# A change to a kernel

A Trainium2 kernel in Tile. Each change is traced through the code before it is run; then its result is given, and at the end why.

## The inputs

From the reference program:

~~~python
D_MODEL = 1024
BATCH = 1
SEQ = 1024
DEPTH = 1
DEC_BATCH = 8
DEC_SEQ = 4
PAST_LEN = 256
PAGE_SIZE = 128
MIX_W = D_MODEL
ML_W = MIX_W // 2
ML_HEADS = 4
ML_HD = ML_W // ML_HEADS
ML_CHUNK = 64
NSA_W = MIX_W - ML_W
NSA_HEADS = 8
NSA_HD = NSA_W // NSA_HEADS
KV_HEADS = 2
Q_PER_KV = NSA_HEADS // KV_HEADS
KV_W = KV_HEADS * NSA_HD
CMP_BLOCK = 32
CMP_STRIDE = 16
CMP_HIDDEN = 256
SEL_BLOCK = 64
N_SELECT = 16
WINDOW = 512
Q_BLOCK = 128
NUM_BUCKETS = 32
REL_MAX_DIST = 128
D_FF = 4 * D_MODEL
ALPHA = (2 * DEPTH) ** 0.25
BETA = (8 * DEPTH) ** -0.25
LN_EPS = 1e-5
NEG = -1e30
FORCE = 1e9
IN_SIZES = (ML_W, ML_W, ML_W, ML_W, ML_HEADS, ML_HEADS, NSA_W, KV_W, KV_W, KV_W, KV_W, KV_W, KV_W, 3 * NSA_HEADS)
N_IN = sum(IN_SIZES)
kernel_name = 'hymba_mlstm_nsa_deepnorm_step'
~~~

The reference program's inputs, by name, type and shape:

~~~text
x_prompt: float32 [1, 1024, 1024]
x_sample: float32 [8, 4, 1024]
cache_cmp_kv: float32 [1, 20, 128, 2, 2, 64]
cache_slc_kv: float32 [1, 20, 128, 2, 2, 64]
cache_win_kv: float32 [1, 8, 256, 2, 2, 64]
state_mlstm_C: float32 [1, 8, 4, 128, 128]
state_mlstm_n: float32 [1, 8, 4, 128]
state_mlstm_m: float32 [1, 8, 4]
page_table: int32 [8, 2]
c_prompt: float32 [1, 1024]
c_sample: float32 [8, 1024]
w_ada: float32 [1, 1024, 6144]
b_ada: float32 [1, 6144]
w_in: float32 [1, 1024, 3360]
b_gate: float32 [1, 8]
ml_norm_g: float32 [1, 512]
cmp_pe: float32 [1, 2, 32, 64]
cmp_w1: float32 [1, 2, 2048, 256]
cmp_w2: float32 [1, 2, 256, 64]
rel_bias: float32 [32, 8]
w_out: float32 [1, 1024, 1024]
ln_g: float32 [1, 2, 1024]
ln_b: float32 [1, 2, 1024]
w_up: float32 [1, 1024, 4096]
w_down: float32 [1, 4096, 1024]
~~~

## The kernel

This version passes the check below. Parts that the changes do not touch are left out, as marked.

~~~python
import math
from contextlib import ExitStack
import numpy as np
import concourse.bass as bass
import concourse.tile as tile
from concourse import mybir
from concourse.masks import make_identity
F32 = mybir.dt.float32
F32R = mybir.dt.float32r
I32 = mybir.dt.int32
AF = mybir.ActivationFunctionType
ALU = mybir.AluOpType
AX = mybir.AxisListType
PSUM = bass.MemoryType.PSUM
DRAM = bass.MemoryType.DRAM
T = 1056
CH = ((0, 384), (384, 384), (768, 288))
TT = [(i * 128, 128) for i in range(8)] + [(1024, 32)]
BIG = 1e30
ALPHA = 2.0 ** 0.25
# ... lines 21 to 23 left out
def split(nc, hi, lo, src):
    nc.scalar.copy(hi, src)
    nc.vector.tensor_tensor(out=lo, in0=src, in1=hi.bitcast(F32), op=ALU.subtract)
def body(tc, io, dbg=None):
    with ExitStack() as top:
        _body(tc, tc.nc, top, io, dbg or {})
def _body(tc, nc, top, io, dbg):
    PE, ACT, DVE, POOL, SP = nc.tensor, nc.scalar, nc.vector, nc.gpsimd, nc.sync
    def pool(name, stack, bufs=1, space=None, side=None):
        kw = {}
        if space is not None:
            kw["space"] = space
        if side is not None:
            kw["side"] = side
        if space is not DRAM:
            kw["reuse_waits"] = "tile"
        return stack.enter_context(tc.tile_pool(name=name, bufs=bufs, **kw))
    def mk(p, shape, dt, tag, bufs=None, name=None):
        kw = {} if bufs is None else {"bufs": bufs}
        return p.tile(list(shape), dt, tag=tag, name=name or tag, **kw)
    cp = pool("const", top)
    dr = pool("scratch", top, space=DRAM)
    psw = pool("psw", top, space=PSUM)
    rs_ = ExitStack()
    wp = pool("wst", rs_, side="right")
    early = ExitStack()
    ce = pool("early", early)
    def wtile(name="w"):
        return mk(psw, [128, 512], F32, "w", bufs=2, name=name)
    def v4(x, t=4):
        return x.rearrange("p (b t) -> p b t", t=t)
    def bc(x, n):
        return x.unsqueeze(2).broadcast_to([x.shape[0], x.shape[1], n])
    pt_sb = mk(ce, [1, 16], I32, "pt_sb")
    SP.dma_start(pt_sb, io["page_table"])
    ident = mk(cp, [128, 128], F32, "ident")
    make_identity(nc, ident)
    ones = mk(ce, [128, 128], F32, "ones")
    DVE.memset(ones, 1.0)
    nhalf = mk(cp, [128, 16], F32, "nhalf")
    POOL.memset(nhalf, -0.5)
    cst = mk(ce, [128, C_N], F32, "cst")
    ut = cst[:, C_UT:C_UT + 128]
    wm = cst[:, C_WM:C_WM + 128]
    def rstd_of(dst, var, eps):
        DVE.tensor_scalar(dst, var, eps, None, op0=ALU.add)
        POOL.tensor_tensor(dst, dst, nhalf[:var.shape[0], :var.shape[1]], op=ALU.pow)
    d_q = mk(dr, [128, 4, T], F32, "d_q")
# ... lines 72 to 79 stand in the diff
    d_sg = mk(dr, [32, 24], F32, "d_sg")
    adaT = mk(cp, [128, 12, 4, 9], F32, "adaT")
    ada = adaT.rearrange("p (m a) c i -> p m (a c) i", m=6)
    badaT = mk(ce, [128, 48], F32, "badaT")
    sil = mk(ce, [128, 8, 32], F32, "sil")
    cT = mk(ce, [128, 8, 9], F32, "cT")
    cth = mk(ce, [128, 8, 9], F32, "cth")
    SP.dma_start(cT, io["cT"])
    DVE.memset(sil, 0.0)
    ACT.activation(cth, cT, AF.Tanh, scale=0.5)
    DVE.tensor_scalar(cth, cth, 0.5, 0.5, op0=ALU.mult, op1=ALU.add)
    DVE.tensor_tensor(out=sil[:, :, 0:9], in0=cth, in1=cT, op=ALU.mult)
    def ada_part(G, c0, nc_, wpool, wbufs, pp, ps, ptile):
# ... lines 93 to 99 left out
        sb = mk(pp, [128, n], F32, "adasb", bufs=1, name=f"adasb{G}{c0}")
        ACT.copy(sb, ps[:, 0:n])
        for cc in range(nc_):
            PE.transpose(ptile[:, 128 * cc:128 * cc + 128], sb[:, 128 * cc:128 * cc + 128], ident)
        v = ptile[:, 0:n].rearrange("p (c j i) -> p j c i", c=nc_, j=4)
        for j in range(4):
            jt = 4 * G + j
            DVE.tensor_tensor(out=adaT[:, jt, c0:c0 + nc_], in0=v[:, j, :, 0:9],
                              in1=bc(badaT[:, 4 * jt + c0:4 * jt + c0 + nc_], 9), op=ALU.add)
    sc1p = mk(ce, [128, 8, 9], F32, "sc1p")
    sc2p = mk(cp, [128, 8, 9], F32, "sc2p")
    g1a = mk(cp, [128, 8, 9], F32, "g1a")
    g2a = mk(cp, [128, 8, 9], F32, "g2a")
# ... lines 113 to 119 left out
    def gelu2(u, x):
        DVE.tensor_tensor(out=u, in0=x, in1=x, op=ALU.mult)
        DVE.tensor_scalar(u, u, 0.044715, 1.0, op0=ALU.mult, op1=ALU.add)
        DVE.tensor_tensor(out=u, in0=u, in1=x, op=ALU.mult)
        ACT.activation(u, u, AF.Tanh, scale=GC)
        DVE.scalar_tensor_tensor(out=x, in0=u, scalar=1.0, in1=x, op0=ALU.add, op1=ALU.mult)
# ... lines 126 to 138 left out
    xs = ExitStack()
    up_ = pool("u", xs, side="right")
    uh = mk(up_, [128, 8, T], F32R, "uh")
    ul = mk(up_, [128, 8, T], F32R, "ul")
    sA = ExitStack()
    pA = pool("pA", sA, side="right")
    s0 = ExitStack()
# ... lines 146 to 149 left out
    def load_w1(s, hf):
        w1[s, hf] = mk(p0, [128, 8, 256], F32, "w1", bufs=3, name=f"w1{s}{hf}")
        SP.dma_start(w1[s, hf], io["cmp_w1"][:, s, 8 * hf:8 * hf + 8])
# ... lines 153 to 169 left out
    for hf in range(2):
        cs = slice(2 * hf, 2 * hf + 2)
        pa = mk(ps0, [128, 512], F32, "ada", bufs=1, name=f"ada0{hf}")
        pt = mk(ps0, [128, 512], F32, "adat", bufs=1, name=f"adat0{hf}")
# ... lines 174 to 176 left out
        for c, (t0, n) in enumerate(CH):
# ... lines 178 to 180 left out
            if hf == 0 and c == 0:
                for k in (0, 4):
                    st = mk(p0, [128, 2, 2, 384], F32, "xk", bufs=3, name=f"wa{k}")
# ... lines 184 to 186 left out
            np_ = min(n, 1024 - t0)
# ... lines 188 to 217 left out
    for i, (t0, m) in enumerate(TT):
        ps = wtile(f"pA{i}") if i % 2 else mk(ps0, [128, 512], F32, "a", bufs=2, name=f"pA{i}")
# ... lines 220 to 246 left out
    def weights(src, name, sp=None):
        st = mk(sp or wp, [128, 1024], F32, "wst", bufs=2 if sp else 1, name="wst")
        SP.dma_start(st, src)
        h = mk(wp, [128, 8, 128], F32R, "wh", bufs=2, name=name + "h")
        l = mk(wp, [128, 8, 128], F32R, "wl", bufs=2, name=name + "l")
        split(nc, h, l, st.rearrange("p (k c) -> p k c", k=8))
        return h, l
    def mm24_steps(ps, w, xh, xl, t0, n):
        for i, (a, b) in enumerate(((w[0], xh), (w[0], xl), (w[1], xh))):
            for k in range(8):
                PE.matmul(ps[:, 0:n], lhsT=a[:, k, :], rhs=b[:, k, t0:t0 + n],
                          start=(i == 0 and k == 0), stop=(i == 2 and k == 7))
                if k % 4 == 3:
                    yield 4 * n / 2400, 0.0
    def mm24(*a):
        for _ in mm24_steps(*a):
            pass
    def proj(mt, evac):
        w = weights(io["w_t"][mt], f"wt{mt}_")
        for c, (t0, n) in enumerate(CH):
# ... lines 267 to 291 left out
    DVE.tensor_scalar(sg, sg, 0.5, 0.5, op0=ALU.mult, op1=ALU.add)
# ... lines 293 to 298 left out
    gv = gn.rearrange("p c k -> p k c")
    DVE.tensor_tensor(out=ga, in0=gv[:, 0:4, :], in1=bc(bg[:, 0:4], 9), op=ALU.add)
    DVE.tensor_tensor(out=fa, in0=gv[:, 4:8, :], in1=bc(bg[:, 4:8], 9), op=ALU.add)
# ... lines 302 to 304 left out
    DVE.scalar_tensor_tensor(out=fa, in0=fa, scalar=0.0, in1=f2, op0=ALU.min, op1=ALU.subtract)
# ... lines 306 to 316 left out
    DVE.tensor_tensor_scan(out=gr[:, 0], data0=ones[0:32], data1=ig[:, 1], initial=0.0, op0=ALU.mult, op1=ALU.add)
    DVE.tensor_tensor(out=gr[:, 1], in0=ig[:, 0], in1=gr[:, 0], op=ALU.subtract)
    DVE.tensor_tensor_scan(out=gr[:, 2], data0=ones[0:32], data1=gr[:, 1], initial=-3e38, op0=ALU.mult, op1=ALU.max)
    pe2 = btile("pe2")
    PE.transpose(pe2[0:1, 0:32], gr[:, 2, 127:128], ident[0:32, 0:32])
    PE.transpose(pe2[0:1, 32:64], gr[:, 0, 127:128], ident[0:32, 0:32])
# ... lines 323 to 325 left out
    for h in range(4):
        DVE.tensor_tensor_scan(out=er[:, 2, 8 * h:8 * h + 8], data0=er[:, 0, 8 * h:8 * h + 8],
                               data1=er[:, 1, 8 * h:8 * h + 8], initial=0.0, op0=ALU.max, op1=ALU.add)
    m3 = v4(er[:, 3], 8)
    m2 = v4(er[:, 2], 8)
# ... lines 331 to 339 left out
    DVE.tensor_tensor(out=gr[:, 3], in0=gr[:, 0], in1=gr[:, 2], op=ALU.add)
# ... lines 341 to 347 left out
    for j, r in enumerate((1, 6, 7)):
        PE.transpose(pgc[:, 32 * j:32 * j + 32], gr[:, r], ident[0:32, 0:32])
    DVE.tensor_copy(gcol, pgc[:, 0:96].rearrange("p (j x) -> p j x", j=3))
    DVE.tensor_scalar(mlg, mlg, 0.5, None, op0=ALU.mult)
    def nsa_tile(mt):
        def evac(ps, c, t0, n):
            rw = mk(pB, [128, 384], F32, "rw", bufs=3, name=f"rw{mt}_{c}")
# ... lines 355 to 362 left out
        for _ in proj(mt, evac):
            pass
    hid = mk(pB, [128, 2, 2, 2, 64], F32, "hid")
    def cmp_prompt(s):
# ... lines 367 to 369 left out
        POOL.memset(cT_[:, :, 1023:1040], 0.0)
        for g in range(2):
            for hf in range(2):
                SP.dma_start(cT_[64 * hf:64 * hf + 64, g, 0:1024 - hf], d_ck[s, 64 * g:64 * g + 64, hf:1024])
# ... lines 374 to 381 left out
        if s == 0:
            POOL.memset(kcP, 0.0)
# ... lines 384 to 388 left out
    sA.close()
    if "stopB" in dbg:
        return
    KSC = 128.0 ** -0.5
    d_gt1 = d_gt.rearrange("a (h c) t -> a h (c t)", h=4)
    mps = {}
    def mtile(name):
        return mk(mps["p"], [128, 512], F32, "m", bufs=1, name=name)
    def tile_A(tag, name):
        return mk(pm, [128, T], F32, tag, bufs=1, name=name)
    LATP, DEN_TOTAL, FILL = 8.0, 185.0, 22.0
    def ada_unit(G, c0):
# ... lines 401 to 406 stand in the diff
            yield from proj(20 + h, lambda ps, c, t0, n: ACT.copy(vT[:, t0:t0 + n], ps[:, 0:n]))
            vn = mk(pm, [128, 8, 129], F32, "vn", bufs=1, name=f"vn{h}")
            POOL.memset(vn[:, :, 128:129], 1.0)
            for q4 in range(2):
                pk = mtile(f"pvt{h}{q4}")
                for c in range(4):
                    o = 512 * q4 + 128 * c
                    PE.transpose(pk[:, 128 * c:128 * c + 128], vT[:, o:o + 128], ident)
                DVE.tensor_copy(vn[:, 4 * q4:4 * q4 + 4, 0:128], pk.rearrange("p (c d) -> p c d", c=4))
            pk = mtile(f"pvs{h}")
            PE.transpose(pk[0:32, 0:128], vT[:, 1024:T], ident)
            DVE.tensor_copy(vS[:, h, 0:128], pk[0:32, 0:128])
            DVE.memset(vS[:, h, 128:129], 1.0)
            yield 1.0, 2.5
            ada_unit(1 + h // 2, 2 * (h % 2))
            yield 1.9, 2.5
            kT = tile_A("b", f"kT{h}")
            yield from proj(4 + h, lambda ps, c, t0, n: ACT.mul(kT[:, t0:t0 + n], ps[:, 0:n], KSC))
            POOL.tensor_copy(kS[:, h], kT[:, 1024:T])
            kw = mk(pm, [128, 8, 128], F32, "kw", bufs=1, name=f"kw{h}")
            for q4 in range(2):
                pk = mtile(f"pk{h}{q4}")
                for c in range(4):
                    o = 512 * q4 + 128 * c
                    PE.transpose(pk[:, 128 * c:128 * c + 128], kT[:, o:o + 128], ident)
                DVE.tensor_tensor(out=kw[:, 4 * q4:4 * q4 + 4], in0=pk.rearrange("p (c d) -> p c d", c=4),
                                  in1=bc(gcol[:, 1, 8 * h + 4 * q4:8 * h + 4 * q4 + 4], 128), op=ALU.mult)
# ... lines 434 to 438 left out
            POOL.tensor_copy(cd, qd[:, :, 127])
            POOL.tensor_tensor(dT, dT, ut.unsqueeze(1).broadcast_to([128, 8, 128]), op=ALU.add)
            for c in range(8):
                ACT.activation(dT[:, c], dT[:, c], AF.Exp, bias=gcol[:, 0, 8 * h + c:8 * h + c + 1])
            yield 1.0, 2.5
            Cs = mk(pm, [128, 8, 129], F32, "Cs", bufs=1, name=f"Cs{h}")
            for c0, nn in ((0, 3), (3, 3), (6, 2)):
                pu = mtile(f"pu{h}{c0}")
                for j in range(nn):
# ... lines 448 to 452 left out
                    else:
                        DVE.scalar_tensor_tensor(out=Cs[:, c], in0=Cs[:, c - 1], scalar=cd[:, c:c + 1], in1=pc,
                                                 op0=ALU.mult, op1=ALU.add)
            SP.dma_start(io["o_Cp"][:, h, :], Cs[:, 7])
            yield 1.8, 2.5
            ada_unit(1 + h // 2, 2 * (h % 2) + 1)
            yield 1.9, 2.5
            qT = tile_A("a", f"qT{h}")
            yield from proj(h, lambda ps, c, t0, n: ACT.copy(qT[:, t0:t0 + n], ps[:, 0:n]))
            POOL.tensor_copy(qS[:, h], qT[:, 1024:T])
            POOL.tensor_tensor(qd, qd, qT[:, 0:1024].rearrange("p (c t) -> p c t", c=8), op=ALU.mult)
            for q4 in range(2):
                pss = mtile(f"pss{h}{q4}")
                for c in range(4):
                    o = 128 * (4 * q4 + c)
                    PE.matmul(pss[:, 128 * c:128 * c + 128], lhsT=kT[:, o:o + 128], rhs=qT[:, o:o + 128], start=True, stop=True)
                DVE.tensor_tensor(out=dT[:, 4 * q4:4 * q4 + 4], in0=pss.rearrange("p (c t) -> p c t", c=4),
                                  in1=dT[:, 4 * q4:4 * q4 + 4], op=ALU.mult)
            yield 1.8, 2.5
# ... lines 472 to 476 left out
            for c0, nn in ((0, 3), (3, 3), (6, 2)):
                pn = mtile(f"pn{h}{c0}")
                for j in range(nn):
                    c = c0 + j
                    PE.matmul(pn[:, 129 * j:129 * j + 129], lhsT=dT[:, c], rhs=vn[:, c], start=True, stop=(c == 0))
                    if c:
                        PE.matmul(pn[:, 129 * j:129 * j + 129], lhsT=qd[:, c], rhs=Cs[:, c - 1], start=False, stop=True)
                pv = pn[:, 0:129 * nn].rearrange("p (c d) -> p c d", d=129)
# ... lines 485 to 488 left out
                DVE.tensor_tensor(out=hs[:, c0:c0 + nn], in0=pv[:, :, 0:128], in1=bc(dd, 128), op=ALU.mult)
                for j in range(nn):
                    DVE.bn_stats(st6[:, c0 + j], hs[:, c0 + j])
                    DVE.bn_aggr(mv[:, c0 + j], st6[:, c0 + j])
                yield 1.2, 2.5
            rstd_of(rs, mv[:, :, 1], EPS)
            for c in range(8):
                DVE.tensor_scalar(hs[:, c], hs[:, c], mv[:, c, 0:1], rs[:, c:c + 1], op0=ALU.subtract, op1=ALU.mult)
            og = tile_A("c", f"og{h}")
            yield from proj(8 + h, lambda ps, c, t0, n: ACT.activation(og[:, t0:t0 + n], ps[:, 0:n], AF.Tanh, scale=0.5))
            DVE.tensor_scalar(og, og, 1.0, mlg[:, h:h + 1], op0=ALU.add, op1=ALU.mult)
            POOL.tensor_copy(oS[:, h], og[:, 1024:T])
            for q4 in range(2):
                ph = mtile(f"ph{h}{q4}")
                for c in range(4):
# ... lines 504 to 511 stand in the diff
            n = int(np.prod(shape[1:]))
            t = tile_A(tag, name) if tag in "abc" else mk(pm, [128, 8, 129] if tag in ("vn", "Cs") else [128, 8, 128], F32, tag, bufs=1, name=name)
            flat = t if tag in "abc" else t.rearrange("p a b -> p (a b)")
            return flat[0:shape[0], 0:n].rearrange("p (a b) -> p a b", a=shape[1]) if len(shape) == 3 else flat[0:shape[0], 0:n]
        sp = {}
        def small(shape, name):
            return mk(pm, shape, F32, "s_" + name, bufs=1, name="s_" + name)
        St = [big(t, [128, 8, 129], f"St{h}") for h, t in enumerate(("a", "b", "vn", "Cs"))]
        for h in range(4):
            SP.dma_start(St[h], io["state"][h])
        s4 = big("qd", [4, 4, 128], "s4")
        DVE.tensor_copy(s4, bc(ident[0:4, 0:4], 128))
# ... lines 524 to 527 left out
        for j in range(2):
            PE.transpose(pr[0:4, 32 * j:32 * j + 32], gS[:, 4 * j:4 * j + 4], ident[0:32, 0:32])
# ... lines 530 to 532 left out
        DVE.tensor_tensor_scan(out=R[:, 2], data0=sm, data1=R[:, 1], initial=0.0, op0=ALU.mult, op1=ALU.add)
        DVE.tensor_tensor(out=R[:, 3], in0=R[:, 0], in1=R[:, 2], op=ALU.subtract)
        DVE.tensor_tensor_scan(out=R[:, 4], data0=sa, data1=R[:, 3], initial=0.0, op0=ALU.add, op1=ALU.max)
        DVE.tensor_tensor(out=v4(R[:, 4]), in0=v4(R[:, 4]), in1=bc(m0, 4), op=ALU.max)
        DVE.tensor_tensor(out=R[:, 5], in0=R[:, 2], in1=R[:, 4], op=ALU.add)
        DVE.tensor_scalar(R[:, 6], R[:, 4], -1.0, None, op0=ALU.mult)
        SP.dma_start(io["o_ms"], v4(R[:, 5])[:, :, 3])
        DVE.tensor_tensor(out=v4(E[:, 0]), in0=v4(R[:, 6]), in1=bc(m0, 4), op=ALU.add)
        DVE.tensor_tensor(out=v4(E[:, 1]), in0=v4(R[:, 3]), in1=bc(v4(R[:, 4])[:, :, 3], 4), op=ALU.subtract)
        DVE.tensor_scalar(E[:, 2], R[:, 5], -1.0, None, op0=ALU.mult)
        ACT.activation(E[:, 0:3], E[:, 0:3], AF.Exp)
        DVE.tensor_copy(E[:, 3, 0:8], v4(E[:, 0])[:, :, 3])
        yield 0.3, 4.0
# ... lines 546 to 549 left out
        PE.transpose(pb[0:32, 160:164], E[:, 1], ident[0:4, 0:4])
        X = small([4, 4, 32], "X")
        DVE.tensor_tensor(out=X, in0=s4[:, :, 0:32], in1=E[:, 2].unsqueeze(1).broadcast_to([4, 4, 32]), op=ALU.mult)
# ... lines 553 to 555 left out
        cdb = v4(cw[:, 0:32], 8)
# ... lines 557 to 562 left out
        POOL.memset(qdm, 0.0)
        POOL.memset(qx, 0.0)
        for h in range(4):
            DVE.tensor_tensor(out=v4(QDM[h], 36)[:, :, 0:4], in0=v4(pb[:, 32 * h:32 * h + 32]), in1=v4(qS[:, h]), op=ALU.mult)
# ... lines 567 to 572 left out
        DVE.tensor_tensor(out=WS, in0=pd[0:32, 0:128].rearrange("p (h t) -> p h t", h=4),
                          in1=cst[0:32, C_DS:C_DS + 32].unsqueeze(1).broadcast_to([32, 4, 32]), op=ALU.add)
        ACT.activation(WS, WS, AF.Exp)
        DVE.tensor_tensor(out=WS, in0=pd[0:32, 128:256].rearrange("p (h t) -> p h t", h=4), in1=WS, op=ALU.mult)
        yield 2.0, 4.0
        pn = mtile("pnS")
        for b in range(8):
            for h in range(4):
                PE.matmul(pn[32 * h:32 * h + 32, 0:129], lhsT=QDM[h][:, 32 * b:32 * b + 32], rhs=St[h][:, b],
                          start=(b == 0), stop=False, tile_position=(0, 32 * h))
        for h in range(4):
            PE.matmul(pn[32 * h:32 * h + 32, 0:129], lhsT=WS[:, h], rhs=vS[:, h], start=False, stop=True,
                      tile_position=(0, 32 * h))
        ACT.activation(dS, pn[:, 128:129], AF.Abs)
        DVE.tensor_tensor(out=dS, in0=dS, in1=emS, op=ALU.max)
        DVE.reciprocal(dS, dS)
        hS = small([128, 128], "hS")
        DVE.tensor_scalar(hS, pn[:, 0:128], dS, None, op0=ALU.mult)
        s6 = small([128, 9], "s6")
        DVE.bn_stats(s6[:, 0:6], hS)
        DVE.bn_aggr(s6[:, 6:8], s6[:, 0:6])
        rstd_of(s6[:, 8:9], s6[:, 7:8], EPS)
        DVE.tensor_scalar(hS, hS, s6[:, 6:7], s6[:, 8:9], op0=ALU.subtract, op1=ALU.mult)
        yield 4.4, 4.0
        pt = mtile("ptS")
# ... lines 598 to 604 stand in the diff
        kwS = big("dT", [32, 4, 128], "kwS")
        DVE.tensor_tensor(out=kwS, in0=pk[0:32].rearrange("p (h d) -> p h d", h=4), in1=bc(weS, 128), op=ALU.mult)
        yield 1.0, 4.0
        for h in range(4):
            vm = big("c", [32, 8, 129], f"vm{h}")
            POOL.tensor_tensor(vm, vS[:, h].unsqueeze(1).broadcast_to([32, 8, 129]), bc(cst[0:32, C_VM:C_VM + 8], 129), op=ALU.mult)
            POOL.tensor_tensor(St[h], St[h], bc(cdb[:, h], 129), op=ALU.mult)
            for b0, nb in ((0, 3), (3, 3), (6, 2)):
                pc = mtile(f"pc{h}{b0}")
                PE.matmul(pc[:, 0:129 * nb], lhsT=kwS[:, h], rhs=vm[:, b0:b0 + nb], start=True, stop=True)
                DVE.tensor_tensor(out=St[h][:, b0:b0 + nb], in0=pc[:, 0:129 * nb].rearrange("p (b d) -> p b d", b=nb),
                                  in1=St[h][:, b0:b0 + nb], op=ALU.add)
            SP.dma_start(io["o_Cs"][h], St[h])
            yield 1.8, 4.0
    dense = mlstm_steps()
    def run_dense(cost):
        while cost > 0:
            cost -= next(dense, (1e9, 0))[0]
    s2 = ExitStack()
    pS = pool("pS", s2, side="right")
# ... lines 625 to 629 left out
    for g in range(2):
        for e in range(2):
            SP.dma_start(qr[64 * g:64 * g + 64, e::2], d_q[64 * e:64 * e + 64, 2 * g:2 * g + 2, 1024:T])
    kn = mk(pS, [128, 2, 32], F32, "kn")
    SP.dma_start(kn, d_k[:, :, 1024:T].rearrange("j p t -> p j t"))
# ... lines 635 to 642 left out
    SP.dma_start(vN, d_v[:, 1024:T, :].rearrange("j t d -> t j d"))
    QF = mk(pS, [128, 8, 2, 4, 4], F32, "QF")
    POOL.memset(QF, 0.0)
# ... lines 646 to 658 left out
    for h in range(2):
        bd = cst[:, C_BD + 8 * h:C_BD + 8 * h + 8]
        DVE.tensor_tensor(out=TM[:, h], in0=NB[:, 128:132].unsqueeze(1).broadcast_to([128, 8, 4]), in1=bc(bd, 4), op=ALU.add)
        DVE.tensor_tensor(out=CM[:, h], in0=c16.unsqueeze(1).broadcast_to([128, 8, 16]), in1=bc(bd, 16), op=ALU.add)
    mN = mk(pS, [128, 4, 32], F32, "mN")
    SP.dma_start(io["o_win"], io["win_raw"][:, 4:256, :])
    def ttr(out, S, bias, init, acc):
        DVE.tensor_tensor_reduce(out=out, in0=S, in1=bias, scale=1.0, scalar=init,
                                 op0=ALU.add, op1=ALU.min, accum_out=acc)
    for h in range(2):
# ... lines 669 to 690 left out
        for j in range(2):
            o, p = 512 * j, 288 * j
            DVE.tensor_scalar(P[:, p:p + 128], S[:, o:o + 128], 0.0, None, op0=ALU.add, op1=ALU.min, accum_out=mn[:, 3:4])
            ttr(P[:, p + 128:p + 256], S[:, o + 128:o + 256], NB[:, 0:128], mn[:, 3:4], mn[:, 4:5])
            ttr(P[:, p + 256:p + 288], S[:, o + 256:o + 288], TM[:, h].rearrange("p b n -> p (b n)"), mn[:, 4:5], mn[:, 1 + j:2 + j])
        for j, (o, n) in enumerate(((576, 128), (0, 288), (288, 288))):
            ACT.activation(P[:, o:o + n], P[:, o:o + n], AF.Exp, bias=mn[:, j:j + 1], scale=-1.0, accum_out=l[:, j:j + 1])
        DVE.reciprocal(l, l)
        DVE.tensor_tensor(out=l, in0=l, in1=gS2[:, h], op=ALU.mult)
        for j, (o, n) in enumerate(((576, 128), (0, 288), (288, 288))):
            DVE.tensor_scalar(P[:, o:o + n], P[:, o:o + n], l[:, j:j + 1], None, op0=ALU.mult)
        PT = mk(pS, [128, 7, 128], F32, "PTs", bufs=1, name=f"PTs{h}")
        pt = xtile(f"ptS{h}")
        for x, o in enumerate((0, 128, 288, 416)):
            PE.transpose(pt[:, 128 * x:128 * x + 128], P[:, o:o + 128], ident)
        ACT.copy(PT[:, 0:4], pt.rearrange("p (x q) -> p x q", x=4))
        pt = xtile(f"ptT{h}")
        PE.transpose(pt[:, 0:128], P[:, 576:704], ident)
        for j in range(2):
            PE.transpose(pt[0:32, 128 + 128 * j:256 + 128 * j], P[:, 288 * j + 256:288 * j + 288], ident)
        ACT.copy(PT[:, 4], pt[:, 0:128])
        DVE.tensor_copy(PT[0:32, 5:7], pt[0:32, 128:384].rearrange("p (x q) -> p x q", x=2))
        ov = xtile(f"oS{h}")[:, 0:128]
        PE.matmul(ov, lhsT=vcS.rearrange("p g d -> p (g d)"), rhs=PT[:, 4], start=True, stop=False)
        for j in range(2):
            for b in range(4):
                for x in range(2):
                    PE.matmul(ov[:, 32 * b:32 * b + 32], lhsT=SV[:, j, b, x], rhs=PT[:, 2 * j + x, 32 * b:32 * b + 32],
                              start=False, stop=False)
        for j in range(2):
            PE.matmul(ov, lhsT=vN[:, j], rhs=PT[0:32, 5 + j], start=False, stop=(j == 1))
        for g in range(2):
            rw_ = slice(64 * g, 64 * g + 64)
            (DVE.tensor_copy if g else ACT.copy)(
                mN[rw_].rearrange("p r (b t) -> p b r t", t=4)[:, 4 * h:4 * h + 4],
# ... lines 726 to 732 stand in the diff
    cmp_prompt(1)
    run_dense(FILL)
    s2.close()
    sB.close()
    s3 = ExitStack()
    pat = pool("pat", s3)
    psa = pool("psa", s3, space=PSUM)
    mps["p"] = psa
    WMX = mk(pat, [128, 384], F32, "WMX")
    POOL.memset(WMX[:, 128:384], 0.0)
    POOL.tensor_copy(WMX[:, 0:128], wm)
    zer = mk(pat, [128, 1], F32, "zer")
    POOL.memset(zer, 0.0)
    def attention_kv(g):
# ... lines 747 to 749 left out
        POOL.memset(CB[:, :, 0:47], 0.0)
        POOL.memset(CB[:, :, 63:120], BIG)
        POOL.tensor_copy(CB[:, :, 47:63], NT[:, :, 15:256:16])
        V = mk(pat, [128, 2, 8, 64], F32, "V", bufs=1, name=f"V{g}")
        K = []
        for j in range(2):
            K.append(mk(pat, [128, 1024], F32R, f"K{j}", bufs=1, name=f"K{g}{j}"))
            SP.dma_start(V[:, j], d_v[j, 0:1024, 64 * g:64 * g + 64].rearrange("(b p) d -> p b d", p=128))
        for hb in range(2):
            for j in range(2):
                kr = mk(pat, [128, 512], F32, "qr", bufs=2, name=f"kr{g}{j}{hb}")
                for hf in range(2):
                    SP.dma_start(kr[64 * hf:64 * hf + 64], d_k[j, 64 * g:64 * g + 64, 512 * hb:512 * hb + 512])
# ... lines 763 to 766 left out
    def q_prep(g, qb):
        t0 = 128 * qb
        q0 = mk(pat, [128, 4, 128], F32, "qr", bufs=2, name=f"qr{g}{qb}")
        for hf in range(2):
            for e in range(2):
                SP.dma_start(q0[64 * hf:64 * hf + 64, e::2], d_q[64 * e:64 * e + 64, 2 * g:2 * g + 2, t0:t0 + 128])
        QH = mk(pat, [128, 4, 128], F32R, "QH", bufs=2, name=f"QH{g}{qb}")
        QL = mk(pat, [128, 4, 128], F32R, "QL", bufs=2, name=f"QL{g}{qb}")
        split(nc, QH, QL, q0)
        return q0, QH, QL
    CUT = {640: 384, 768: 512, 896: 512, 1024: 512}
    def score_steps(g, qb, r, kvd, qd):
        NT, CB, V, K = kvd
        q0, QH, QL = qd
        nb, k0w, head = qb + 1, max(0, qb - 4), 4 * g + r
        nsel, nwin = 128 * nb, 128 * (nb - k0w)
        nw = 256 if nb > 1 else 128
        P = mk(pat, [128, 1728], F32, "P", bufs=NP, name=f"P{head}_{qb}")
        mn = mk(pat, [128, 8], F32, "mn", bufs=4, name=f"mn{head}_{qb}")
        l = mk(pat, [128, 3], F32, "l", bufs=4, name=f"l{head}_{qb}")
        for br in (1, 2):
# ... lines 788 to 793 left out
            for c0, w in parts:
                last = c0 + w == n
                S = mk(psa, [128, 512], F32, "S", bufs=NS, name=f"S{head}_{qb}_{br}_{c0}")
                for i, Q in enumerate((QH, QL)):
# ... lines 798 to 807 left out
                if last:
                    ttr(P[:, o + n - nw:o + n], S[:, far:w], NT[:, r, 256 - nw:256], init, mn[:, br:br + 1])
                    if br == 2:
                        ttr(P[:, 1664:1728], S[:, w:w + 64], CB[:, r, 56 - 8 * qb:120 - 8 * qb], 3e38, mn[:, 0:1])
# ... lines 812 to 815 left out
                    if br == 2:
                        DVE.reciprocal(l, l)
                        DVE.tensor_tensor(out=l, in0=l, in1=sg[:, qb, 3 * head:3 * head + 3], op=ALU.mult)
                        DVE.tensor_scalar(P[:, 0:nsel], P[:, 0:nsel], l[:, 1:2], None, op0=ALU.mult)
                        POOL.tensor_scalar(P[:, 1024:1024 + nwin], P[:, 1024:1024 + nwin], l[:, 2:3], 1.0, op0=ALU.mult, op1=ALU.mult)
                        POOL.tensor_scalar(P[:, 1664:1728], P[:, 1664:1728], l[:, 0:1], 1.0, op0=ALU.mult, op1=ALU.mult)
                yield cost, P
    def blocks_of(g, qb, kvd):
        V, k0w = kvd[2], max(0, qb - 4)
        b = [(128 * x, 128, V[:, 0, x]) for x in range(qb + 1)]
        b += [(1024 + 128 * x, 128, V[:, 1, k0w + x]) for x in range(qb + 1 - k0w)]
        return b + [(1664, 64, vcP[:, g])]
    def turn(name, P, bl, e):
        pt = mk(psa, [128, 512], F32, "pt", bufs=2, name=f"pt{name}")
        p = mk(pat, [128, 4, 128], F32, "PT", bufs=4, name=f"PT{name}")
        for x, (o, w, _) in enumerate(bl):
            PE.transpose(pt[0:w, 128 * x:128 * x + 128], P[:, o:o + w], ident)
        nf = sum(b[1] == 128 for b in bl)
        if nf:
            (ACT.copy if e == 0 else DVE.tensor_copy)(p[:, 0:nf], pt[:, 0:128 * nf].rearrange("p (x q) -> p x q", q=128))
        if nf < len(bl):
            DVE.tensor_copy(p[0:64, nf], pt[0:64, 128 * nf:128 * nf + 128])
        return p
    NS, NP = 2, 3
    L_S, L_P, L_T = 1.6, LATP, 1.6
    heads = [(g, qb, r) for g in range(2) for qb in range(8) for r in range(4)]
    kv, qd_, acc_o, Pt, pready = {}, {}, {}, {}, {}
    now = [0.0]
    def score_queue():
        for i, (g, qb, r) in enumerate(heads):
            yield "need", i
            if (g, qb) not in qd_:
                if g not in kv:
                    kv[g] = attention_kv(g)
                qd_[g, qb] = q_prep(g, qb)
                yield "wait", 4.0
            for cost, P in score_steps(g, qb, r, kv[g], qd_[g, qb]):
                Pt[i] = P
                yield "cost", cost
            pready[i] = now[0] + L_P
    def pair_queue():
        for i in range(0, 64, 2):
            g, qb, r = heads[i]
            bl = blocks_of(g, qb, kv[g]) if g in kv else None
            yield "head", i
            bl = blocks_of(g, qb, kv[g])
            if r == 0:
                acc_o[g, qb] = mk(psa, [128, 256], F32, "o", bufs=1, name=f"o{g}{qb}")
            op = acc_o[g, qb]
            groups = [bl[x:x + 4] for x in range(0, len(bl), 4)]
            todo = []
            def products(x0, grp, ps):
                for x, (o, w, vv) in enumerate(grp):
                    for e in range(2):
                        PE.matmul(op[64 * e:64 * e + 64, 64 * r:64 * r + 128], lhsT=vv, rhs=ps[e][0:w, x],
                                  start=(x0 + x == 0), stop=(x0 + x == len(bl) - 1), tile_position=(0, 64 * e))
                return "cost", 0.22 * len(grp)
            for gi, grp in enumerate(groups):
                ps = []
                for e in range(2):
                    if e == 1 and gi == 0:
                        yield "head", i + 1
                    ps.append(turn(f"{i}_{gi}_{e}", Pt[i + e], grp, e))
                    yield "cost", 0.11 * len(grp)
                todo.append((4 * gi, grp, ps))
                if gi:
                    yield products(*todo.pop(0))
            done_heads[0] = i + 2
            yield "wait", L_T
            while todo:
                yield products(*todo.pop(0))
# ... lines 887 to 893 stand in the diff
        def __init__(self, it):
            self.it, self.at, self.need, self.end = it, 0.0, None, False
            self.pull()
        def pull(self):
            while True:
                x = next(self.it, None)
                if x is None:
                    self.end = True
                    return 0.0
                k, v = x
                if k == "cost":
                    return v
                if k == "wait":
                    self.at = max(self.at, now[0] + v)
                    self.need = None
                    return 0.0
                self.need = (k, v)
                return 0.0
        def ready(self):
            if self.end:
                return 1e9
            if self.need:
                k, v = self.need
                if k == "need":
# ... lines 918 to 949 stand in the diff
            else:
                qs.need = None
                c = qs.pull()
                if c:
# ... lines 954 to 997 stand in the diff
        for hf in range(2):
# ... lines 999 to 1044 stand in the diff
        rs = [(mk(pd_, [128, T], F32R, "rh", bufs=4, name=f"rh{f}"), mk(pd_, [128, T], F32R, "rl", bufs=4, name=f"rl{f}"))
              for f in fs]
        for c, (t0, n) in enumerate(CH):
            for w, (rh, rl), f in zip(ws, rs, fs):
                ps = wtile(f"pu{f}{c}")
                mm24(ps, w, u2h, u2l, t0, n)
                r = mk(pu_, [128, 384], F32, "r", bufs=2, name=f"r{f}{c}")
                ACT.activation(r[:, 0:n], ps[:, 0:n], AF.Relu)
                POOL.tensor_tensor(r[:, 0:n], r[:, 0:n], r[:, 0:n], op=ALU.mult)
                split(nc, rh[:, t0:t0 + n], rl[:, t0:t0 + n], r[:, 0:n])
        out = []
        for (rh, rl), f in zip(rs, fs):
            st = mk(pu_, [128, 1024], F32, "wst", bufs=2, name="wst")
            SP.dma_start(st, io["w_down"][f])
            dh = mk(pd_, [128, 1024], F32R, "dh", bufs=4, name=f"dh{f}")
            dl = mk(pd_, [128, 1024], F32R, "dl", bufs=4, name=f"dl{f}")
            split(nc, dh, dl, st)
            out.append((rh, rl, dh, dl))
        return out
    def down(fs, c, evac):
        t0, n = CH[c]
        for m in range(8):
            ps = mk(psd, [128, 512], F32, "d", bufs=4, name=f"pd{c}{m}")
            o = slice(128 * m, 128 * m + 128)
            nf = len(fs)
            for x, (rh, rl, dh, dl) in enumerate(fs):
                for i, (a, b) in enumerate(((dh, rh), (dh, rl), (dl, rh))):
                    PE.matmul(ps[:, 0:n], lhsT=a[:, o], rhs=b[:, t0:t0 + n], start=(x == 0 and i == 0),
# ... lines 1073 to 1085 stand in the diff
                ACT.copy(a[:, np_:n], ps[:, np_:n])
        return evac
    def add(c):
        t0, n = CH[c]
        np_ = min(n, 1024 - t0)
        def evac(m, a, ps):
            DVE.scalar_tensor_tensor(out=a[:, 0:np_], in0=ps[:, 0:np_], scalar=g2a[:, m, 0:1], in1=a[:, 0:np_],
                                     op0=ALU.mult, op1=ALU.add)
            if np_ < n:
                DVE.tensor_tensor(out=a[:, np_:n], in0=ps[:, np_:n], in1=a[:, np_:n], op=ALU.add)
        return evac
# ... lines 1097 to 1110 stand in the diff
            for m in range(8):
                a = acc[:, m, 1024:T]
                DVE.tensor_tensor(out=v4(a), in0=v4(a), in1=bc(g2a[:, m, 1:9], 4), op=ALU.mult)
# ... lines 1114 to 1125 stand in the diff
    x = np.concatenate([xp, xs], 0)
    a = {}
    a["xT"] = x.T.reshape(8, 128, T).transpose(1, 0, 2)
    c = np.concatenate([i["c_prompt"], i["c_sample"]], 0)
    a["cT"] = c.T.reshape(8, 128, 9).transpose(1, 0, 2)
    a["w_ada"] = i["w_ada"][0].reshape(8, 128, 3, 4, 512).transpose(2, 0, 1, 3, 4)
    a["badaT"] = i["b_ada"][0].reshape(48, 128).T
    w = i["w_in"][0]
    o = np.cumsum([0, 512, 512, 512, 512, 4, 4, 512, 128, 128, 128, 128, 128, 128, 24])
# ... lines 1135 to 1146 left out
    a["mlgT"] = i["ml_norm_g"][0].reshape(4, 128).T
# ... lines 1148 to 1164 left out
    a["state_m"] = i["state_mlstm_m"][0].T
    a["page_table"] = i["page_table"].reshape(1, 16)
    a["rel_bias"] = i["rel_bias"]
    wo = i["w_out"][0]
    a["w_out"] = wo.reshape(8, 128, 8, 128).transpose(2, 1, 0, 3).reshape(8, 128, 1024)
    a["w_up"] = i["w_up"][0].reshape(8, 128, 32, 128).transpose(2, 1, 0, 3).reshape(32, 128, 1024)
    a["w_down"] = i["w_down"][0].reshape(32, 128, 1024)
    a["lnT"] = np.stack([i["ln_g"][0, 0].reshape(8, 128).T, i["ln_b"][0, 0].reshape(8, 128).T], 1)
    a["ln2"] = np.stack([i["ln_g"][0, 1], i["ln_b"][0, 1]])
# ... lines 1174 to 1198 left out
_OUTS = {
    "o_y": (T, 1024), "o_kT": (4, 128, T), "o_sv": (T, 128), "o_wv": (T, 128),
    "o_win": (8, 252, 256), "o_Cp": (128, 4, 129), "o_mp": (1, 4), "o_Cs": (4, 128, 8, 129), "o_ms": (4, 8),
}
def finish(r):
# ... lines 1204 to 1211 left out
    def smp(z):
# ... lines 1213 to 1224 left out
    arrays, io = {}, {}
    for name, a in prepare({k: np.asarray(v) for k, v in inputs.items()}).items():
        arrays[f"in_{name}"] = a
        io[name] = nc.dram_tensor(f"in_{name}", a.shape, mybir.dt.from_np(a.dtype), kind="ExternalInput").ap()
    for name, shape in _OUTS.items():
        io[name] = nc.dram_tensor(name, shape, F32, kind="ExternalOutput").ap()
# ... lines 1231 to 1234 left out
~~~

## The check

Each version is built for the chip and then run in the instruction-level simulator with its race detector on. The run must end, and the outputs must be finite and agree with the reference within bounds. A version can fail by a data race, a semaphore race, a deadlock, NaN or inf, wrong values, a read of memory that it has not written, or a refusal by the build. The simulator fills memory that was never written with NaN and refuses most reads of bytes that still belong to an earlier tile. Tile gives a tile its slot at its first write; tiles of one tag take their slots in the order in which the code first writes them, while other ready work may be reordered; a deadlock over slots is found when the kernel is built.

## Change 1, to the kernel above

~~~diff
--- before.py
+++ after.py
@@ -72,8 +72,8 @@
     d_k = mk(dr, [2, 128, T], F32, "d_k")
     d_ck = mk(dr, [2, 128, T], F32, "d_ck")
     d_v = mk(dr, [2, T, 128], F32, "d_v")
-    d_mix = mk(dr, [128, 8, T], F32, "d_mix")
-    d_x1 = mk(dr, [128, 8, T], F32, "d_x1")
+    d_mix = [mk(dr, [128, 8, n], F32, f"d_mix{c}") for c, (_, n) in enumerate(CH)]
+    d_x1 = [mk(dr, [128, 8, n], F32, f"d_x1{c}") for c, (_, n) in enumerate(CH)]
     d_rb = mk(dr, [8, 384], F32, "d_rb")
     d_rt = mk(dr, [8, 128, 383], F32, "d_rt")
     d_gt = mk(dr, [2, 32, 128], F32, "d_gt")
@@ -401,6 +401,7 @@
         pa = mtile(f"ada{G}{c0}")
         pt = mtile(f"adat{G}{c0}")
         ada_part(G, c0, 1, pm, 2, pm, pa, pt)
+    heads_done = [False]
     def mlstm_steps():
         for h in range(4):
             vT = tile_A("a", f"vT{h}")
@@ -504,8 +505,11 @@
                     PE.transpose(ph[:, 128 * c:128 * c + 128], hs[:, 4 * q4 + c], ident)
                 o = og[:, 512 * q4:512 * q4 + 512]
                 DVE.tensor_tensor(out=o, in0=ph, in1=o, op=ALU.mult)
-                SP.dma_start(d_mix[:, h, 512 * q4:512 * q4 + 512], o)
+                for c, x in ((q4, 384 - 256 * q4), (q4 + 1, 128 + 128 * q4)):
+                    a, b = (384 * c, 384 * c + x) if c > q4 else (512 * q4, 512 * q4 + x)
+                    SP.dma_start(d_mix[c][:, h, a - 384 * c:b - 384 * c], og[:, a:b])
             yield 1.0, 2.5
+        heads_done[0] = True
         yield from sample_mlstm()
     def sample_mlstm():
         def big(tag, shape, name):
@@ -598,7 +602,7 @@
         PE.transpose(pt[:, 0:128], hS, ident)
         mS = hS.rearrange("p (h t) -> p h t", h=4)
         DVE.tensor_tensor(out=mS, in0=pt[:, 0:128].rearrange("p (h t) -> p h t", h=4), in1=oS, op=ALU.mult)
-        SP.dma_start(d_mix[:, 0:4, 1024:T], mS)
+        SP.dma_start(d_mix[2][:, 0:4, 256:288], mS)
         pk = mtile("pkS")
         for h in range(4):
             PE.transpose(pk[0:32, 128 * h:128 * h + 128], kS[:, h], ident)
@@ -726,7 +730,7 @@
                 ov[rw_].rearrange("p (b g r t) -> p g b r t", g=2, r=4, t=4)[:, g])
     for g in range(2):
         for e in range(2):
-            SP.dma_start(d_mix[64 * e:64 * e + 64, 4 + 2 * g:6 + 2 * g, 1024:T], mN[64 * g:64 * g + 64, e::2])
+            SP.dma_start(d_mix[2][64 * e:64 * e + 64, 4 + 2 * g:6 + 2 * g, 256:288], mN[64 * g:64 * g + 64, e::2])
     nsa_tile(12)
     nsa_tile(13)
     cmp_prompt(0)
@@ -887,7 +891,8 @@
             if r == 2:
                 ob = mk(pat, [128, 4, 128], F32, "PT", bufs=4, name=f"ob{g}{qb}")[:, 0:2]
                 ACT.copy(ob, op.rearrange("p (r t) -> p r t", r=2))
-                SP.dma_start(d_mix[:, 4 + 2 * g:6 + 2 * g, 128 * qb:128 * qb + 128], ob)
+                x = 128 * (qb % 3)
+                SP.dma_start(d_mix[qb // 3][:, 4 + 2 * g:6 + 2 * g, x:x + 128], ob)
                 yield "wait", 1.0
     done_heads = [0]
     class Queue:
@@ -918,32 +923,51 @@
                     return self.at if v < done_heads[0] + NP else 1e8
                 return max(self.at, pready.get(v, 1e8))
             return self.at
-    with ExitStack():
-        att_total = sum(0.9 * (2 * (qb + 1) + min(qb + 1, 5) + 1.3) / 2 * 0.67 for _, qb, _ in heads)
-        att_done = den_done = 0.0
-        qs, qp = Queue(score_queue()), Queue(pair_queue())
-        dn_at, dn_end = 0.0, False
-        s_free = [0.0] * NS
-        while not (qs.end and qp.end):
-            t = now[0]
-            rp, rs_a = qp.ready(), max(qs.ready(), s_free[0])
-            behind = att_done / att_total <= den_done / DEN_TOTAL + 0.01
-            best = min(rp, rs_a)
-            use_att = best <= t and (behind or dn_end or dn_at > t)
-            if not use_att and not dn_end and dn_at <= t:
-                x = next(dense, None)
-                if x is None:
-                    dn_end, dn_at = True, 1e9
-                    continue
-                now[0] += x[0]
-                den_done += x[0]
-                dn_at = now[0] + x[1]
-                continue
-            if not use_att:
-                nxt = min(best, dn_at)
-                assert nxt < 1e7, (rp, rs_a, dn_at)
-                now[0] = max(t, nxt)
-                continue
+    xw = ExitStack()
+    wo = {}
+    ys = {}
+    def gated_add(out, ps, gv, m, x, n, smp):
+        np_ = n - 32 if smp else n
+        DVE.scalar_tensor_tensor(out=out[:, 0:np_], in0=ps[:, 0:np_], scalar=gv[:, m, 0:1], in1=x[:, 0:np_],
+                                 op0=ALU.mult, op1=ALU.add)
+        if smp:
+            DVE.tensor_tensor(out=v4(out[:, np_:n]), in0=v4(ps[:, np_:n]), in1=bc(gv[:, m, 1:9], 4), op=ALU.mult)
+            DVE.tensor_tensor(out=out[:, np_:n], in0=out[:, np_:n], in1=x[:, np_:n], op=ALU.add)
+    def wout_steps(c):
+        if not wo:
+            xs.close()
+            wo["p"] = pool("p4a", xw, side="right")
+            DVE.tensor_scalar(sc2p, ada[:, 4], 1.0, None, op0=ALU.add)
+            DVE.tensor_scalar(g1a, ada[:, 2], 1.0 / ALPHA, None, op0=ALU.mult)
+            DVE.tensor_scalar(g2a, ada[:, 5], 1.0 / ALPHA, None, op0=ALU.mult)
+        pw = wo["p"]
+        t0, n = CH[c]
+        mh = mk(pw, [128, 8, 384], F32R, "mh", bufs=1, name=f"mh{c}")
+        ml = mk(pw, [128, 8, 384], F32R, "ml", bufs=1, name=f"ml{c}")
+        for k in range(0, 8, 2):
+            mr = mk(pw, [128, 2, 384], F32, "mr", bufs=2, name=f"mr{c}{k}")
+            SP.dma_start(mr[:, :, 0:n], d_mix[c][:, k:k + 2])
+            split(nc, mh[:, k:k + 2, 0:n], ml[:, k:k + 2, 0:n], mr[:, :, 0:n])
+        for m in range(8):
+            w = weights(io["w_out"][m], f"wo{c}{m}")
+            xc = mk(pw, [128, 384], F32, "xc", bufs=2, name=f"xc{c}{m}")
+            SP.dma_start(xc[:, 0:n], io["xT"][:, m, t0:t0 + n])
+            ps = wtile(f"po{c}{m}")
+            yield from mm24_steps(ps, w, mh, ml, 0, n)
+            ys[c, m] = mk(pw, [128, 384], F32, "y", bufs=14, name=f"y{c}{m}")
+            gated_add(ys[c, m], ps, g1a, m, xc, n, c == 2)
+    att_total = sum(0.9 * (2 * (qb + 1) + min(qb + 1, 5) + 1.3) / 2 * 0.67 for _, qb, _ in heads)
+    att_done = den_done = 0.0
+    qs, qp = Queue(score_queue()), Queue(pair_queue())
+    dn_at, dn_end = 0.0, False
+    s_free = [0.0] * NS
+    fill, filled = None, 0
+    while not (qs.end and qp.end and dn_end):
+        t = now[0]
+        rp, rs_a = qp.ready(), max(qs.ready(), s_free[0])
+        behind = att_done / att_total <= den_done / DEN_TOTAL + 0.01
+        best = min(rp, rs_a)
+        if best <= t and (behind or dn_at > t):
             if rp <= t:
                 qp.need = None
                 c = qp.pull()
@@ -954,44 +978,54 @@
                     s_free = s_free[1:] + [now[0] + c + L_S]
             now[0] += c
             att_done += c
-        for x in dense:
+        elif dn_at <= t:
+            x = next(dense, None)
+            if x is None:
+                dn_end, dn_at = True, 1e9
+                continue
+            now[0] += x[0]
+            den_done += x[0]
+            dn_at = now[0] + x[1]
+        else:
+            if fill is None and heads_done[0] and filled < 2 and done_heads[0] >= 44 + 12 * filled:
+                fill = wout_steps(filled)
+            if fill is not None:
+                x = next(fill, None)
+                if x is None:
+                    fill, filled = None, filled + 1
+                    continue
+                now[0] += x[0]
+            else:
+                nxt = min(best, dn_at)
+                assert nxt < 1e7
+                now[0] = max(t, nxt)
+    while filled < 2:
+        for _ in fill or wout_steps(filled):
             pass
-    DVE.tensor_scalar(sc2p, ada[:, 4], 1.0, None, op0=ALU.add)
-    DVE.tensor_scalar(g1a, ada[:, 2], 1.0 / ALPHA, None, op0=ALU.mult)
-    DVE.tensor_scalar(g2a, ada[:, 5], 1.0 / ALPHA, None, op0=ALU.mult)
+        fill, filled = None, filled + 1
     s3.close()
     ml_s.close()
-    xs.close()
     early.close()
     if "stopC" in dbg:
+        xw.close()
         rs_.close()
         return
     EPA = EPS / ALPHA ** 2
-    xr = ExitStack()
-    u2p = pool("u2", xr, side="right")
+    s6 = ExitStack()
+    u2p = pool("u2", s6)
     u2h = mk(u2p, [128, 8, T], F32R, "u2h")
     u2l = mk(u2p, [128, 8, T], F32R, "u2l")
     s4_ = ExitStack()
     p4 = pool("p4", s4_)
     ps4 = pool("ps4", s4_, space=PSUM)
-    def gated_add(out, ps, gv, m, x, n, smp):
-        np_ = n - 32 if smp else n
-        DVE.scalar_tensor_tensor(out=out[:, 0:np_], in0=ps[:, 0:np_], scalar=gv[:, m, 0:1], in1=x[:, 0:np_],
-                                 op0=ALU.mult, op1=ALU.add)
-        if smp:
-            DVE.tensor_tensor(out=v4(out[:, np_:n]), in0=v4(ps[:, np_:n]), in1=bc(gv[:, m, 1:9], 4), op=ALU.mult)
-            DVE.tensor_tensor(out=out[:, np_:n], in0=out[:, np_:n], in1=x[:, np_:n], op=ALU.add)
-    def norm_rows(pp, psp, name, cols, rows, ptag, pbufs):
+    def norm_rows(pp, pts, name, cols, rows):
         xn = mk(pp, [128, 1024], F32, "xn", bufs=3, name=f"xn{name}")
         st = mk(pp, [128, 16], F32, "lst", bufs=3, name=f"lst{name}")
         mv, rs = st[0:rows, 12:14], st[0:rows, 14:16]
-        pts = []
         for hf in range(2):
-            pt = mk(psp, [128, 512], F32, ptag, bufs=pbufs, name=f"pn{name}_{hf}")
             for x in range(4):
-                PE.transpose(pt[0:rows, 128 * x:128 * x + 128], cols[4 * hf + x], ident)
-            DVE.bn_stats(st[0:rows, 6 * hf:6 * hf + 6], pt[0:rows])
-            pts.append(pt)
+                PE.transpose(pts[hf][0:rows, 128 * x:128 * x + 128], cols[4 * hf + x], ident)
+            DVE.bn_stats(st[0:rows, 6 * hf:6 * hf + 6], pts[hf][0:rows])
         DVE.bn_aggr(mv, st[0:rows, 0:12])
         rstd_of(rs[:, 0:1], mv[:, 1:2], EPA)
         DVE.tensor_scalar(rs[:, 1:2], mv[:, 0:1], rs[:, 0:1], -1.0, op0=ALU.mult, op1=ALU.mult)
@@ -999,46 +1033,40 @@
             ACT.activation(xn[0:rows, 512 * hf:512 * hf + 512], pts[hf][0:rows], AF.Identity,
                            scale=rs[:, 0:1], bias=rs[:, 1:2])
         return xn
-    for c, (t0, n) in enumerate(CH):
-        smp = c == 2
-        mh = mk(p4, [128, 8, 384], F32R, "mh", bufs=2, name=f"mh{c}")
-        ml = mk(p4, [128, 8, 384], F32R, "ml", bufs=2, name=f"ml{c}")
-        for k in range(8):
-            mr = mk(p4, [128, 384], F32, "mr", bufs=3, name=f"mr{c}{k}")
-            SP.dma_start(mr[:, 0:n], d_mix[:, k, t0:t0 + n])
-            split(nc, mh[:, k, 0:n], ml[:, k, 0:n], mr[:, 0:n])
-        ys = []
-        for m in range(8):
-            w = weights(io["w_out"][m], f"wo{c}{m}", p4)
-            xc = mk(p4, [128, 384], F32, "xc", bufs=3, name=f"xc{c}{m}")
-            SP.dma_start(xc[:, 0:n], io["xT"][:, m, t0:t0 + n])
-            ps = wtile(f"po{c}{m}")
-            mm24(ps, w, mh, ml, 0, n)
-            y = mk(p4, [128, 384], F32, "y", bufs=10, name=f"y{c}{m}")
-            gated_add(y, ps, g1a, m, xc, n, smp)
-            ys.append(y)
+    def ln1(c):
+        t0, n = CH[c]
         tts = [(o, min(128, n - o)) for o in range(0, n, 128)]
-        xns = [norm_rows(p4, ps4, f"a{c}{o}", [y[:, o:o + rows] for y in ys], rows, "t", 4) for o, rows in tts]
+        xns = []
+        for o, rows in tts:
+            pts = [mk(ps4, [128, 512], F32, "t", bufs=4, name=f"pn{c}{o}{hf}") for hf in range(2)]
+            xns.append(norm_rows(p4, pts, f"a{c}{o}", [ys[c, m][:, o:o + rows] for m in range(8)], rows))
         for f in range(8):
             pt = mk(ps4, [128, 512], F32, "t2", bufs=2, name=f"pb{c}{f}")
             for (o, rows), xn in zip(tts, xns):
                 PE.transpose(pt[:, o:o + rows], xn[0:rows, 128 * f:128 * f + 128], ident[0:rows, 0:rows])
             x1 = mk(p4, [128, 384], F32, "x1", bufs=2, name=f"x1{c}{f}")
             ACT.activation(x1[:, 0:n], pt[:, 0:n], AF.Identity, scale=lnT[:, 0, f:f + 1], bias=lnT[:, 1, f:f + 1])
-            SP.dma_start(d_x1[:, f, t0:t0 + n], x1[:, 0:n])
+            SP.dma_start(d_x1[c][:, f], x1[:, 0:n])
             u = mk(p4, [128, 384], F32, "u2t", bufs=2, name=f"u2t{c}{f}")
-            np_ = n - 32 if smp else n
+            np_ = min(n, 1024 - t0)
             DVE.tensor_scalar(u[:, 0:np_], x1[:, 0:np_], sc2p[:, f, 0:1], ada[:, 3, f, 0:1], op0=ALU.mult, op1=ALU.add)
-            if smp:
+            if np_ < n:
                 DVE.tensor_tensor(out=v4(u[:, np_:n]), in0=v4(x1[:, np_:n]), in1=bc(sc2p[:, f, 1:9], 4), op=ALU.mult)
                 DVE.tensor_tensor(out=v4(u[:, np_:n]), in0=v4(u[:, np_:n]), in1=bc(ada[:, 3, f, 1:9], 4), op=ALU.add)
             split(nc, u2h[:, f, t0:t0 + n], u2l[:, f, t0:t0 + n], u[:, 0:n])
+    ln1(0)
+    ln1(1)
+    for _ in wout_steps(2):
+        pass
+    ln1(2)
     s4_.close()
+    xw.close()
     s5 = ExitStack()
     pacc = pool("acc", s5)
     acc = mk(pacc, [128, 8, T], F32, "acc")
     pd_ = pool("pd", s5)
     psd = pool("psd", s5, space=PSUM)
+    xr = ExitStack()
     pu_ = pool("pu", xr, side="right")
     def up(fs):
         ws = [weights(io["w_up"][f], f"wu{f}", pu_) for f in fs]
@@ -1073,13 +1101,13 @@
                               stop=(x == nf - 1 and i == 2))
             evac(m, acc[:, m, t0:t0 + n], ps[:, 0:n])
     x1s = mk(pd_, [128, 8, 32], F32, "x1s")
-    SP.dma_start(x1s, d_x1[:, :, 1024:T])
+    SP.dma_start(x1s, d_x1[2][:, :, 256:288])
     def first(c):
         t0, n = CH[c]
         np_ = min(n, 1024 - t0)
         def evac(m, a, ps):
             x1 = mk(pu_, [128, 384], F32, "x1", bufs=2, name=f"x1f{c}{m}")
-            SP.dma_start(x1[:, 0:np_], d_x1[:, m, t0:t0 + np_])
+            SP.dma_start(x1[:, 0:np_], d_x1[c][:, m, 0:np_])
             DVE.scalar_tensor_tensor(out=a[:, 0:np_], in0=ps[:, 0:np_], scalar=g2a[:, m, 0:1], in1=x1[:, 0:np_],
                                      op0=ALU.mult, op1=ALU.add)
             if np_ < n:
@@ -1097,14 +1125,21 @@
     prev = None
     for j in range(16):
         cur = up([2 * j, 2 * j + 1])
-        if prev is not None:
+        if j == 15:
+            prev = prev + cur
+        elif j:
             for c in range(3):
                 down(prev, c, (first if j == 1 else add)(c))
-        prev = cur
+            prev = cur
+        else:
+            prev = cur
     xr.close()
-    pf = pool("pf", s5, side="right")
+    rs_.close()
+    fs = ExitStack()
+    pf = pool("pf", fs, side="right")
     ln2 = mk(pf, [128, 2, 1024], F32, "ln2")
     SP.dma_start(ln2, bass.AP(io["ln2"].tensor, 0, [[0, 128], [1024, 2], [1, 1024]]))
+    nt = 0
     for c, (t0, n) in enumerate(CH):
         down(prev, c, add(c))
         if c == 2:
@@ -1114,12 +1149,16 @@
             DVE.tensor_tensor(out=acc[:, :, 1024:T], in0=acc[:, :, 1024:T], in1=x1s, op=ALU.add)
         for o in range(0, n, 128):
             rows = min(128, n - o)
-            xn = norm_rows(pf, psd, f"f{c}{o}", [acc[:, m, t0 + o:t0 + o + rows] for m in range(8)], rows, "t", 2)
+            pts = [wtile(f"pnf{c}{o}{hf}") if nt % 2 else mk(psd, [128, 512], F32, "t", bufs=2, name=f"pnf{c}{o}{hf}")
+                   for hf in range(2)]
+            xn = norm_rows(pf, pts, f"f{c}{o}", [acc[:, m, t0 + o:t0 + o + rows] for m in range(8)], rows)
             DVE.tensor_tensor(out=xn[0:rows], in0=xn[0:rows], in1=ln2[0:rows, 0], op=ALU.mult)
-            POOL.tensor_tensor(xn[0:rows], xn[0:rows], ln2[0:rows, 1], op=ALU.add)
+            (DVE if c == 2 else POOL).tensor_tensor(xn[0:rows], xn[0:rows], ln2[0:rows, 1], op=ALU.add)
             SP.dma_start(io["o_y"][t0 + o:t0 + o + rows, :], xn[0:rows])
+            nt += 1
+    fs.close()
     s5.close()
-    rs_.close()
+    s6.close()
 def prepare(i):
     f = np.float32
     xp, xs = i["x_prompt"][0], i["x_sample"].reshape(32, 1024)
~~~

### Trace

1. The hunks, in order.
   - `d_mix` and `d_x1` become three DRAM tiles each, of width 384, 384 and 288.
   - `heads_done` flag is added.
   - The mLSTM head store into `d_mix` becomes two DMAs per `q4`.
   - The sample stores, from `mS` and `mN`, go to `d_mix[2][..., 256:288]`.
   - The attention store `ob` goes to `d_mix[qb // 3]`.
   - The scheduling loop gains a `fill` branch running `wout_steps`, which closes `xs`, opens `p4a` on the right and uses tags `mh`, `ml`, `mr`, `xc`, `y` (14 slots), `wst`, `wh`, `wl` and PSUM tag `w`.
   - `u2` moves to the left side under `s6`.
   - `norm_rows` takes its PSUM tiles as an argument; `ln1(c)` is split off.
   - `d_x1` reads are re-indexed, the last `up` is joined to `prev`, and the final norm alternates `w` and `t` banks. The last chunk's bias add goes to DVE.

2. Sample stores. The global columns 1024:1056 less 768 are 256:288. `mS` covers rows 0:4 and `mN` covers rows 4:8 for `g` 0 and 1. Chunk 2's sample columns are fully written.

3. Attention store. `qb = 0` gives tile 0, `x = 0`; `qb = 2` gives tile 0, `x = 256`; `qb = 3` gives tile 1, `x = 0`; `qb = 5` gives tile 1, `x = 256`; `qb = 6, 7` give tile 2, `x = 0` and 128. Rows 4:6 and 6:8 come from `g` 0 and 1. Rows 4:8 are complete for columns 0:1024.

4. Head store, lines `for c, x in ((q4, 384 - 256 * q4), (q4 + 1, 128 + 128 * q4))` and `a, b = (384 * c, 384 * c + x) if c > q4 else (512 * q4, 512 * q4 + x)`.
   - `q4 = 0`, first pair: `c = 0, x = 384`, so `a, b = 0, 384`; `d_mix[0][:, h, 0:384]`.
   - `q4 = 0`, second pair: `c = 1, x = 128`, so `a, b = 384, 512`; `d_mix[1][:, h, 0:128]`.
   - `q4 = 1`, first pair: `c = 1, x = 128`, so `a, b = 512, 640`; `d_mix[1][:, h, 128:256]`.
   - `q4 = 1`, second pair: `c = 2, x = 256`, so `a, b = 768, 1024`; `d_mix[2][:, h, 0:256]`.

   Are the global columns 640:768 stored? The old line stored `512 * q4:512 * q4 + 512`, thus 512:1024 for `q4 = 1`. The new pair stores 128 + 256 = 384 columns of the 512. `d_mix[1][:, h, 256:384]` gets nothing here, for each `h` in 0..3.

5. Does any other line write those bytes? The `mS` store touches only `d_mix[2]`, and so does `mN`. The `ob` store with `qb = 5` writes `d_mix[1][:, ..., 256:384]`, but on rows 4:6 and 6:8 only. Rows 0:4 at 256:384 stay unwritten. No initialising memset of the DRAM tiles is printed, and the tiles carry new names of their own.

6. Who reads them? `wout_steps(1)` has `n = 384` and runs `SP.dma_start(mr[:, :, 0:n], d_mix[c][:, k:k + 2])`. For `k = 0` and `k = 2` this takes all 384 columns of rows 0:4, the hole included. `split` then copies them on ACT into `mh` and subtracts on DVE into `ml`. The matmul at `c = 1` takes `mh[:, k, 0:384]`, so output columns 256:384 sum the hole for every `m`. The hole holds the fill for unwritten memory, NaN, and the path leads to `y`, the norm and `o_y`. No mask or guard lies between.

7. Start of the fill. Is chunk 0 complete when `done_heads[0] >= 44`? `done_heads[0] = i + 2` is set at `i = 42`, before `yield "wait", L_T`, before the last `products`, and before the `ob` store of `g = 1, qb = 2`. The branch needs both queues and dense to be waiting at that time. If so, `next(fill)` traces the loads of `d_mix[0]` rows 6:8, columns 256:384, ahead of the store, and Tile would have no earlier writer to order them after. Whether it happens turns on the model clock and left-out costs, so this stays possible only. It too would read unwritten bytes.

8. `xs.close()` inside the fill. Are `uh` and `ul` still to be read? The printed `proj` calls in `mlstm_steps` all come before `heads_done[0] = True`, and `sample_mlstm` shows only `mtile` products. The `ada_unit` calls stand in the head loop as well. The close is after the last printed reader, and `p4a` stands on the right where `u` stood.

9. Tag `y`. Chunks 0 and 1 make 16 tiles on 14 slots before `ln1(0)` is written. `y[1,6]` needs the slot of `y[0,0]`, whose readers are the transposes in `ln1(0)`. Is there a cycle? Those transposes need `y[0,*]`, `ident` and tag `t` of `ps4`; `bn_stats`, `rstd_of` and the ACT pass need nothing of chunk 1. The held tiles `po1,6` and `po1,7` take both `w` banks, which `ln1` does not use. The blocked `gated_add` is not ready, so other ready work can go first. The slot frees and no cycle appears.

10. Tag `t` with 4 slots serves 6 tiles in `ln1(0)`. Each pair is released by the ACT pass into `xn`, whose 3 slots match 3 row tiles. That closes. In the final norm, `pts` alternates a pair of `w` and a pair of `t`, each with 2 slots; both tiles of a pair are live together and fit.

11. Pool stack. Left: `s3`, `ml_s` and `early` close, then `u2`, `p4`, later `acc`, `pd`. Right: `xw` closes before `pu`, `xr` closes, `rs_` closes, then `pf`. No new operand puts POOL on PSUM: the changed bias add works on `xn` in SBUF. `prev + cur` has 4 entries, matching `bufs=4` for `rh`, `rl`, `dh`, `dl`, with `nf = 4` for the stop flag.

12. Weighing. The store gap of step 4 occurs on every schedule: 128 columns of four row blocks are never written, and chunk 1 reads them. The early fill of step 7 is only possible. The `y` slots, the pool order and the banks close. The forecast is that NaN enters `mr` and `mh` in chunk 1 and spreads to the outputs. Since the simulator fills unwritten memory with NaN, NaN is the likelier report; a report as an unwritten read is the near alternative.

Verdict before the run: it produces NaN or inf (chance of passing: 3 in 100).

### Result

The version produced NaN or inf.

~~~text
NonfiniteError: d_mix1_86 has 32768 nan elements, 33.33333333333333%
~~~

## Trying a fix

Steps 4 to 6 found this fault. The message's 32768 is 128 partitions × 2 rows × 128 columns, one third of the 98304 elements that one `mr` load takes from `d_mix[1]`. The first width must be 384 at `q4 = 0` and 256 at `q4 = 1`.

~~~diff
--- before.py
+++ after.py
@@ -506,5 +506,5 @@
                 o = og[:, 512 * q4:512 * q4 + 512]
                 DVE.tensor_tensor(out=o, in0=ph, in1=o, op=ALU.mult)
-                for c, x in ((q4, 384 - 256 * q4), (q4 + 1, 128 + 128 * q4)):
+                for c, x in ((q4, 384 - 128 * q4), (q4 + 1, 128 + 128 * q4)):
                     a, b = (384 * c, 384 * c + x) if c > q4 else (512 * q4, 512 * q4 + x)
                     SP.dma_start(d_mix[c][:, h, a - 384 * c:b - 384 * c], og[:, a:b])
~~~

At `q4 = 1` the first pair now gives `a, b = 512, 768`, so `d_mix[1][:, h, 128:384]` is stored and the four pieces cover columns 0:1024 once. The remaining risk is step 7's early fill: at `filled = 1` the bound 56 is met before the `ob` store of `g = 1, qb = 5`, which would leave a hole of the same size in rows 6:8. No message names `d_mix0`, which weighs somewhat against an early fill. Chance of passing: 86 in 100.

The patched version passed the check.

The run confirms the width cure: the check passes and the NaN is gone; the patched version was not run on a chip. The patch cures the fault. It adds no order and gives up no overlap or part of the change; both stores per `q4` and the chunk tiles stay. The early fill that the forecast feared did not fail this schedule, but the bounds 44 and 56 are unaltered, and they alone do not rule it out; the costs that set the model clock are partly in left-out lines.

## Why change 1 failed

The rule that decides is the check's: memory never written holds NaN. The missing bytes come from the code's arithmetic. Before the change these lines were protected by one store of the full 512 columns per `q4`, which left no widths to add up.

A chip would be harmed too (not run): no instruction puts the head results in those bytes, so the output projection would multiply whatever the DRAM scratch held.

The trace in hindsight. The forecast of NaN was right. Step 4 decided it by running both pairs for both values of `q4`; steps 5 and 6 closed the other writers and found the reader. These three steps hold.

Step 12 left open whether NaN or an unwritten read would be reported; the message settles NaN, at the load from `d_mix1`. It names the source of that load, so the spread to the outputs that steps 6 and 12 forecast is not shown by this run.

Step 7 called an early fill possible only, relying on left-out costs. The patched version has the same threshold and the same place for `done_heads[0] = i + 2`, and passes, so its schedule did not fail there. Steps 8 to 11, on the pools, slots and banks, rest partly on left-out lines; the patched version passes with those parts unaltered, which agrees with their outcome but tests none of them alone.

To carry over. When one store is split over several tiles with computed widths, evaluate every start and end for each loop value and add the widths up against the old range, then check that no gap is read later.
